# A change to a kernel

A Trainium2 kernel in raw Bass. Each change is traced through the code before it is run; then its result is given, and at the end why.

## The inputs

From the reference program:

~~~python
D_MODEL = 1024
BATCH = 1
SEQ = 256
DEPTH = 2
N_A_LAYERS = DEPTH // 2
N_B_LAYERS = DEPTH - N_A_LAYERS
CONV_WIDTH = 3
SB_HEADS = 16
SB_HEAD_DIM = D_MODEL // SB_HEADS
Q_BLOCK = 128
PEER_HEADS = 8
PEER_N_KEYS = 128
PEER_N_EXPERTS = PEER_N_KEYS * PEER_N_KEYS
PEER_KEY_DIM = 128
PEER_QUERY_DIM = 2 * PEER_KEY_DIM
PEER_TOPK = 16
TOKEN_CHUNK = 128
RMS_EPS = 1e-6
kernel_name = "yoco_shortconv_stickbreaking_peer"
_drawn_inputs = setup_inputs
def setup_inputs(seed: int = 0) -> dict:
    key = jax.random.key(seed)
    ks = jax.random.split(key, 16)
    D = D_MODEL
    f32 = jnp.float32
    nrm = lambda k, shape, s: jax.random.normal(k, shape, f32) * s
    return {
        "x": nrm(ks[0], (BATCH, SEQ, D), 1.0),
        "norm_mix": 1.0 + nrm(ks[1], (DEPTH, D), 0.02),
        "norm_ffn": 1.0 + nrm(ks[2], (DEPTH, D), 0.02),
        "conv_w_in": nrm(ks[3], (N_A_LAYERS, D, 3 * D), D ** -0.5),
        "conv_kernel": nrm(ks[4], (N_A_LAYERS, CONV_WIDTH, D), CONV_WIDTH ** -0.5),
        "conv_w_out": nrm(ks[5], (N_A_LAYERS, D, D), D ** -0.5),
        "norm_kv": 1.0 + nrm(ks[6], (D,), 0.02),
        "w_kv": nrm(ks[7], (D, 2 * SB_HEADS * SB_HEAD_DIM), D ** -0.5),
        "attn_w_q": nrm(ks[8], (N_B_LAYERS, D, SB_HEADS * SB_HEAD_DIM), D ** -0.5),
        "attn_w_o": nrm(ks[9], (N_B_LAYERS, SB_HEADS * SB_HEAD_DIM, D), D ** -0.5),
        "peer_w_query": nrm(ks[10], (DEPTH, D, PEER_HEADS * PEER_QUERY_DIM), D ** -0.5),
        "peer_subkeys": nrm(ks[11], (DEPTH, PEER_HEADS, 2, PEER_N_KEYS, PEER_KEY_DIM), PEER_KEY_DIM ** -0.5),
        "peer_u": nrm(ks[12], (DEPTH, PEER_N_EXPERTS, D), D ** -0.5),
        "peer_v": nrm(ks[13], (DEPTH, PEER_N_EXPERTS, D), PEER_HEADS ** -0.5),
        "norm_final": 1.0 + nrm(ks[14], (D,), 0.02),
    }
def setup_inputs(seed=0):
    import zlib
    import numpy as np
    out = dict(_drawn_inputs(seed))
    spreads = {}
    factors = {'norm_kv': 3.89, 'norm_final': 2.877}
    for name, (base, spread) in spreads.items():
        noise = np.random.default_rng([zlib.crc32(name.encode()), seed]).standard_normal(out[name].shape)
        drawn = base * np.exp(spread * noise) if base else spread * noise
        out[name] = __import__('jax').numpy.asarray(drawn.astype(out[name].dtype))
    for name, factor in factors.items():
        out[name] = (out[name] * factor).astype(out[name].dtype)
    return out
~~~

## The kernel

This version passes the check below. Parts that the changes do not touch are left out, as marked.

~~~python
from contextlib import ExitStack
import concourse.bass as bass
from concourse import mybir
F32 = mybir.dt.float32
U32 = mybir.dt.uint32
ALU = mybir.AluOpType
ACT = mybir.ActivationFunctionType
AX_X = mybir.AxisListType.X
P = 128
EPS = 1e-6
FOUND = -3.0e38
MASKED = -1.0e4
COLS = 256
W_RING = 3
# ... lines 15 to 17 left out
GROUP = 8
def trunk(nc, x, norm_mix, norm_ffn, conv_w_in, conv_kernel, conv_w_out, norm_kv, w_kv,
          attn_w_q, attn_w_o, peer_w_query, peer_subkeys, peer_u, peer_v, norm_final, out):
    _, T, D = x.shape
    LAYERS, HEADS, _, KEYS, KD = peer_subkeys.shape
    EXPERTS = peer_u.shape[1]
    TAPS = conv_kernel.shape[1]
    CH = T // P
    KT = D // P
# ... lines 27 to 29 left out
    NH = CH * HEADS
    STEPS = LAYERS * NH
    GROUPS = TOPK // GROUP
# ... lines 33 to 35 left out
    NB = D // COLS
    BY_DVE = GROUP // 2
    SLOTS = HEADS * GROUPS
    fills, FILL = [], {}
    turn = {"block": [0, 1], "side": [2, 3]}
    def fill(by, bank, *name):
        if bank in turn:
            turn[bank].reverse()
# ... lines 44 to 86 stand in the diff
        halves.append(name)
    def fills_of_pair(c, m, bank):
        half_block("queries", c, m)
# ... lines 90 to 95 left out
    PAIRS_OF_HEADS = HEADS // 2
    assert NB == 4 and SLOTS == 16 and PAIRS_OF_HEADS == 4
    for c in range(CH):
        if c == 1:
# ... lines 100 to 105 stand in the diff
        fill("act", 1, "qry", c, 0)
        fills_of_logits(c, 0)
# ... lines 108 to 137 left out
        for half in range(2):
# ... lines 139 to 142 left out
        for half in range(2):
# ... lines 144 to 155 left out
    def nth(n):
        by = fills[n][0]
        return sum(f[0] == by for f in fills[:n + 1])
    blocks, BLOCK, freed_by = [], {}, []
# ... lines 160 to 163 left out
    def stream_whole(w, col, filled, *name):
        stream(w, KT, col, ("bank", FILL[filled]), *name)
    def stream_halves(w, col, used, *name):
        stream(w, (0, KT // 2), col, ("half", HALF[used]), *name, 0)
# ... lines 168 to 174 stand in the diff
        stream_whole(conv_w_out[0], q * COLS, ("out0", q // 2), "out0", q)
    for hd in range(HEADS):
        stream_whole(peer_w_query[0], hd * COLS, ("query", 0, 1, hd), "query", 0, hd)
    def stream_pair(c, m, last=None):
# ... lines 179 to 198 left out
            stream_pair(c, m)
    stream_pair(1, 2)
# ... lines 201 to 207 stand in the diff
        if BLOCK["out", 0] <= m < BLOCK["out", 0] + W_KEPT:
            w_slot.append(KEPT + m - BLOCK["out", 0])
        elif m >= BLOCK["queries", 1, 0, 0]:
# ... lines 211 to 219 left out
    with ExitStack() as ctx:
        def sb(name, shape, dt=F32):
            return ctx.enter_context(nc.sbuf_tensor(name, shape, dt))
        def sem(name):
            return ctx.enter_context(nc.semaphore(name))
        ident = sb("ident", [P, P])
        keep = sb("keep", [P, P])
        hide = sb("hide", [P, P])
# ... lines 228 to 240 stand in the diff
        subT = sb("subT", [P, 2 * HEADS, KEYS])
        scores = sb("scores", [P, NH, 2 * KEYS])
# ... lines 243 to 256 left out
        gate_sum = sb("gate_sum", [P, 2])
        gate_inv = sb("gate_inv", [P, 2])
# ... lines 259 to 268 stand in the diff
        kvT, mixT = xT[:, :, 0:P], xT[:, :, P:T]
        def work(c, part):
            a = scores[:, c * HEADS + part * HEADS // 2:c * HEADS + (part + 1) * HEADS // 2, :]
# ... lines 272 to 277 left out
        flat = rows[:, :, :].rearrange("p s d -> p (s d)")
        w_place = [wring[:, j] for j in range(W_RING)] + [
# ... lines 280 to 286 stand in the diff
        conv_u = by_group(spare[:, :])
        conv_halo = sb("conv_halo", [P, NB, 2, TAPS - 1])
        gatedT = value[:, :, :].rearrange("p c (k t) -> p (c k) t", t=T)
# ... lines 290 to 296 left out
        xn_near = ctx.enter_context(nc.psum_tensor("xn_near", [P, 2, 512], F32))
        banks = ctx.enter_context(nc.psum_tensor("banks", [P, 4, 512], F32))
# ... lines 299 to 305 stand in the diff
        v_landed = [sem(f"v_landed{j}") for j in range(V_SLOTS)]
        bank_done = sem("bank_done")
        half_done = sem("half_done")
        bank_read = {"act": sem("bank_read_by_act"), "dve": sem("bank_read_by_dve")}
        dve_step = sem("dve_step")
        act_step = sem("act_step")
        squares = sem("squares")
        means = sem("means")
        estimates = sem("estimates")
        normed = sem("normed")
        expert_ready = sem("expert_ready")
        top_ready = sem("top_ready")
        gate_done = sem("gate_done")
        slot_clear = sem("slot_clear")
        search_clear = sem("search_clear")
        dot_done = sem("dot_done")
        gelu_done = sem("gelu_done")
        coef_ready = sem("coef_ready")
        diag_ready = sem("diag_ready")
        v_used = sem("v_used")
        chunk_added = sem("chunk_added")
        out_done = sem("out_done")
        out_added = sem("out_added")
        log_done = sem("log_done")
        soft_ready = sem("soft_ready")
        expo_ready = sem("expo_ready")
        weight_ready = sem("weight_ready")
        stream_ready = sem("stream_ready")
        stored = sem("stored")
        block = ctx.enter_context(nc.Block())
        def query_slot(layer, c, hd):
            return QUERY_SLOT[c, hd]
        def wait_filled(eng, *name):
            eng.wait_ge(bank_done, FILL[name] + 1)
        def wait_read(eng, *name):
            n = FILL[name]
            eng.wait_ge(bank_read[fills[n][0]], nth(n))
        def wait_input(eng, norm, c):
            if norm == "mix0":
                eng.wait_ge(x_loaded[c], 16)
            elif norm == "ffn0" and c == 0:
                eng.wait_ge(out_added, 2)
            elif norm == "ffn0":
                wait_read(eng, "out0", 1)
# ... lines 350 to 353 left out
            else:
                eng.wait_ge(chunk_added, CH * (norm == "final") + c + 1)
        def wide(at, n):
            return at.rearrange("p k n -> p (k n)").rearrange("p (k n) -> p k n", n=n)
        def wait_freed(eng, m):
            by, n = freed_by[m]
            eng.wait_ge(half_done if by == "half" else bank_done, n + 1)
        def normed_count(norm, c):
# ... lines 362 to 375 stand in the diff
                at = w_place[w_slot[m]]
                if col is None:
                    sp.dma_start(at.rearrange("p k n -> p (k n)").rearrange("p (k n) -> p k n", n=KD),
                                 w.rearrange("h s n d -> n (h s) d")).then_inc(w_landed[w_slot[m]], 16)
                else:
                    k, count = (0, KT) if rows == KT else rows
                    n = KT * COLS // count
                    sp.dma_start(wide(at, n),
                                 w.rearrange("(k p) n -> p k n", p=P)[:, k:k + count, col:col + n]).then_inc(w_landed[w_slot[m]], 16)
            for c in range(CH):
                sp.wait_ge(normed, normed_count("final", c))
                sp.dma_start(out[0, c * P:(c + 1) * P, :], xn[:, :]).then_inc(stored, 16)
            sp.wait_ge(stored, 16 * CH)
        @block.gpsimd
        def _(pool):
            nc.gpsimd.memset(ident[:], 0.0).then_inc(consts, 1)
# ... lines 392 to 403 left out
            nc.gpsimd.affine_select(out=later[:], in_=later[:], compare_op=ALU.is_ge, fill=0.0, base=0,
                                    pattern=[[-1, P]], channel_multiplier=1).then_inc(consts, 1)
# ... lines 406 to 414 stand in the diff
                    pool.wait_ge(expert_ready, n + 1)
                    pool.sem_inc(slot_clear, 1)
                    for g in range(GROUPS):
                        for j in range(GROUP):
                            if not (isinstance(n, int) and n == 0 and g == 0):
                                pool.wait_ge(dot_done, GROUP * (GROUPS * n + g - 1) + j + 1)
                                pool.sem_inc(slot_clear, 1)
# ... lines 422 to 427 left out
                        for j in range(GROUP):
# ... lines 429 to 432 left out
                            else:
                                pool.wait_ge(v_used, TOPK * n + k - V_SLOTS + 1)
                                pool.sem_inc(slot_clear, 1)
# ... lines 436 to 442 left out
        def _(pe):
            taken = [0]
            halved = [0]
            def take(*name):
                bank = open_bank(*name)
                close(*name)
                return bank
# ... lines 450 to 456 left out
            def open_bank(*name):
                n = FILL[name]
                before = [f for f in range(n) if fills[f][1] == fills[n][1]]
                if before:
                    pe.wait_ge(bank_read[fills[before[-1]][0]], nth(before[-1]))
                return banks[:, fills[n][1], :]
            def weights_of(*name):
                m = BLOCK[name]
                pe.wait_ge(w_landed[w_slot[m]], 16 * (before_in_slot(m)[1] + 1))
                return w_place[w_slot[m]]
            def to_features(bank, w, xt, tokens):
                for s in range(2):
                    for k in range(KT):
                        last = nc.tensor.matmul(bank[:, s * tokens:(s + 1) * tokens], w[:, k, s * P:(s + 1) * P], xt[:, k, :],
                                                start=(k == 0), stop=(k == KT - 1))
                last.then_inc(bank_done, 1)
# ... lines 473 to 517 left out
            def out_half(c, half):
                bank = take("out0", half) if c else sums[:, half, :]
                for q in range(2):
                    last = to_tokens(bank[:, q * COLS:(q + 1) * COLS], weights_of("out0", 2 * half + q),
                                     gatedT[:, :, c * P:(c + 1) * P])
                last.then_inc(bank_done if c else out_done, 1)
            def transpose_norm(norm, c):
                pe.wait_ge(normed, normed_count(norm, c))
                for half in range(2):
                    bank = take("turn", norm, c, half)
                    for q in range(4):
                        k = 4 * half + q
                        last = nc.tensor.transpose(bank[:, q * P:(q + 1) * P], normed_at(norm, c)[:, k * P:(k + 1) * P], ident[:])
                    last.then_inc(bank_done, 1)
            def query(layer, c, hd):
                to_features(take("query", layer, c, hd), weights_of("query", layer, hd), xT[:, :, c * P:(c + 1) * P], P)
            def score(layer, c, hd):
                wait_read(pe, "query", layer, c, hd)
                bank = take("score", layer, c, hd)
                for p in range(2):
                    last = nc.tensor.matmul(bank[:, p * P:(p + 1) * P], queryT[:, query_slot(layer, c, hd), p, :],
                                            subT[:, 2 * hd + p, :], start=True, stop=True)
                last.then_inc(bank_done, 1)
            def combine(n, b, g, end=TOPK):
                first = isinstance(n, int) and n % HEADS == 0
                if g == 0 and first and n:
                    pe.wait_ge(chunk_added, n // HEADS)
# ... lines 545 to 557 left out
            def transpose_subkeys(layer, quarters=range(2 * HEADS // 4)):
                raw = weights_of("subkeys", layer).rearrange("p k n -> p (k n)")
                for n in quarters:
                    bank = take("subkeys", layer, n)
                    for q in range(4):
# ... lines 563 to 576 stand in the diff
                    for blk in range(1 - c, 2):
                        kc = c - 1 + blk
                        for q in range(2):
                            at, hp = 2 * blk + q, 2 * j + q
# ... lines 581 to 583 left out
                    last.then_inc(bank_done, 1)
            def exponents(c, j):
                pe.wait_ge(soft_ready, NB * c + j + 1)
# ... lines 587 to 596 left out
            def heads_out(c, j):
                pe.wait_ge(weight_ready, NB * c + j + 1)
                bank = take("heads", c, j)
                for e in range(2):
                    for q in range(2):
                        for blk in range(1 - c, 2):
                            hd = 4 * j + 2 * q + e
                            last = nc.tensor.matmul(bank[e * DH:(e + 1) * DH, q * P:(q + 1) * P],
                                                    value[:, c - 1 + blk, hd * DH:(hd + 1) * DH],
                                                    soft[:, e, (2 * blk + q) * P:(2 * blk + q + 1) * P],
                                                    start=(q == 0 and blk == 1 - c), stop=(blk == 1),
                                                    skip_group_check=True)
# ... lines 609 to 619 stand in the diff
                    to_features(take("qry", c, 0), weights_of("qry", c, 0), mixT, P)
                if t == 2:
# ... lines 622 to 672 left out
                if t == 12:
                    transpose_norm("ffn1", c)
                    wait_read(pe, "turn", "ffn1", c, 1)
# ... lines 676 to 680 left out
                if t == 14:
                    query_pair(c, 1)
# ... lines 683 to 726 stand in the diff
                    n = HEADS * (1 + c) + t // GROUPS
                    combine(n, n % 2, t % GROUPS)
# ... lines 729 to 742 left out
            for g in range(GROUPS):
                combine(STEPS - 1, 1, g, TOPK - BY_DVE)
# ... lines 745 to 751 stand in the diff
                steps[0] += 1
                act.wait_ge(act_step, steps[0])
            read_last = [-1]
            def read(name, dst, view=lambda bank: bank, scale=1.0):
                n = FILL[name]
                assert fills[n][0] == "act" and n > read_last[0], name
                read_last[0] = n
                act.wait_ge(bank_done, n + 1)
                nc.scalar.activation(dst, view(banks[:, fills[n][1], :]), ACT.Copy, scale=scale).then_inc(bank_read["act"], 1)
            def by_tokens(bank):
                return bank.rearrange("p (k t) -> p k t", t=P)
            def norm_sums(norm, c):
                wait_input(act, norm, c)
                nc.scalar.activation(normed_at(norm, c), h[:, c, :], ACT.Square, accum_out=stat[:, 0, c:c + 1]).then_inc(squares, 1)
                act.wait_ge(means, normed_count(norm, c))
                own(nc.scalar.activation(stat[:, 2, c:c + 1], stat[:, 1, c:c + 1], ACT.Ln))
                nc.scalar.activation(stat[:, 3, c:c + 1], stat[:, 2, c:c + 1], ACT.Exp, scale=-0.5).then_inc(estimates, 1)
# ... lines 769 to 771 left out
            def turned_norm(norm, c, dst):
                for half in range(2):
                    read(("turn", norm, c, half), dst[:, 4 * half:4 * half + 4, :], by_tokens)
            last_in_slot = [None, None]
            def queries(layer, c, hd):
                slot = query_slot(layer, c, hd)
                if last_in_slot[slot]:
                    wait_filled(act, *last_in_slot[slot])
                last_in_slot[slot] = ("score", layer, c, hd)
                read(("query", layer, c, hd), queryT[:, slot, :, :],
                     lambda bank: bank[:, 0:2 * P].rearrange("p (s t) -> p s t", s=2))
            def scored(layer, c, hd):
                read(("score", layer, c, hd), scores[:, c * HEADS + hd, :], lambda bank: bank[:, 0:2 * KEYS])
            def gates(n, b):
                act.wait_ge(top_ready, n + 1)
                nc.scalar.activation(gate[b][:], top[b][:], ACT.Exp, bias=negmax[:, b:b + 1],
                                     accum_out=gate_sum[:, b:b + 1]).then_inc(gate_done, 1)
            def weigh(n, b, g, part=None):
# ... lines 790 to 795 left out
                act.wait_ge(coef_ready, GROUPS * n + g + 1 + (part or 0))
                for j in js:
                    k = g * GROUP + j
                    if not (isinstance(n, int) and n == 0 and g == 0):
                        act.wait_ge(v_used, TOPK * n + k - GROUP + 1)
                    nc.scalar.activation(diag[:, j, :], ident[:], ACT.Copy, scale=coef[b][:, k:k + 1]).then_inc(diag_ready, 1)
# ... lines 802 to 821 left out
            def weights(c, j):
                wait_read(act, "z", c, j, 1)
                s = soft[:, :, (1 - c) * T:]
                nc.scalar.activation(s, s, ACT.Exp).then_inc(weight_ready, 1)
            def pair_scored(c, m):
# ... lines 827 to 832 stand in the diff
                    read(("gain", c, half), gain[:, half * 512:(half + 1) * 512])
# ... lines 834 to 850 left out
            def mixer_slot(c, t):
# ... lines 852 to 857 stand in the diff
                    key_made(c, 0)
# ... lines 859 to 898 left out
                    gain_made(c)
# ... lines 900 to 950 stand in the diff
                    if c == 1 and t == 0:
# ... lines 952 to 978 left out
        def _(dve):
            done = [0]
# ... lines 981 to 988 left out
            def need_apart(value):
                need(value)
                if not isinstance(value, int):
                    dve.sem_inc(search_clear, 1)
            def norm_stream(norm, c):
                mean, y, r, t = (stat[:, q, c:c + 1] for q in (1, 3, 4, 5))
                dve.wait_ge(squares, normed_count(norm, c))
                nc.vector.tensor_scalar(mean, stat[:, 0, c:c + 1], 1.0 / D, EPS, ALU.mult, ALU.add).then_inc(means, 1)
                dve.wait_ge(estimates, normed_count(norm, c))
                need(mark(nc.vector.tensor_tensor(t, y, y, ALU.mult)))
                need(mark(nc.vector.tensor_tensor(t, t, mean, ALU.mult)))
                need(mark(nc.vector.tensor_scalar(t, t, -0.5, 1.5, ALU.mult, ALU.add)))
                need(mark(nc.vector.tensor_tensor(r, y, t, ALU.mult)))
# ... lines 1002 to 1012 stand in the diff
                    wait_filled(dve, "turn", norm, c, half)
                    for t, (dst, col) in enumerate(outs):
                        g = vecs[:, col + 4 * half:col + 4 * half + 4].unsqueeze(2).to_broadcast([P, 4, P])
                        ins = nc.vector.tensor_tensor(dst[:, 4 * half:4 * half + 4, :],
                                                      bank_of("turn", norm, c, half).rearrange("p (k t) -> p k t", t=P), g, ALU.mult)
                    ins.then_inc(bank_read["dve"], 1)
            def add_mixer(c):
                for half in range(2):
                    at = h[:, c, half * 512:(half + 1) * 512]
                    if c == 0:
                        dve.wait_ge(out_done, half + 1)
                        nc.vector.tensor_tensor(at, sums[:, half, :], at, ALU.add).then_inc(out_added, 1)
                    else:
                        wait_filled(dve, "out0", half)
                        nc.vector.tensor_tensor(at, bank_of("out0", half), at, ALU.add).then_inc(bank_read["dve"], 1)
# ... lines 1028 to 1092 left out
            def step(n, b, chunk, at, layer, look=True, scored=None):
# ... lines 1094 to 1100 left out
                if scored:
                    wait_read(dve, *scored)
# ... lines 1103 to 1107 left out
            def expert_pair(i, chunk, layer, last=False):
                scored = ("scoring", chunk, PAIRS_OF_HEADS - 1)
# ... lines 1110 to 1126 left out
            def softplus(c, j):
                dve.wait_ge(log_done, NB * c + j + 1)
# ... lines 1129 to 1134 left out
            def exponent(c, j):
                dve.wait_ge(expo_ready, NB * c + j + 1)
                if c:
                    nc.vector.tensor_scalar(soft[:, :, 0:T], banks[:, 2:4, 0:T], 0.0, None, ALU.min)
                for e in range(2):
                    nc.vector.scalar_tensor_tensor(out=soft[:, e, T:].rearrange("p (q t) -> p q t", t=P),
                                                   in0=bank_of("z", c, j, e)[:, T:].rearrange("p (q t) -> p q t", t=P),
                                                   scalar=0.0, in1=hide[:].unsqueeze(1).to_broadcast([P, 2, P]),
                                                   op0=ALU.min, op1=ALU.add).then_inc(bank_read["dve"], 1)
            def mixer_slot(c, t):
# ... lines 1145 to 1150 stand in the diff
                if t in (4, 6, 8, 10):
                    exponent(c, (t - 4) // 2)
                if t == 12:
                    for half in range(2):
                        wait_filled(dve, "out", c, half)
                        at = h[:, c, half * 512:(half + 1) * 512]
                        nc.vector.tensor_tensor(at, bank_of("out", c, half), at, ALU.add).then_inc(bank_read["dve"], 1)
# ... lines 1158 to 1171 stand in the diff
                wait_filled(dve, "conv", c, j, 1)
                nc.vector.tensor_tensor(u[:, :, TAPS - 1 + at.start:TAPS - 1 + at.stop], c_bank, conv_h[:, j % 2, :, at],
                                        ALU.mult).then_inc(bank_read["dve"], 1)
                wait_read(dve, "conv", c, j, 1)
                if c == 0:
                    mark(nc.vector.tensor_copy(conv_halo[:, j], u[:, :, P:P + TAPS - 1]))
                elif c == 1:
                    need(mark(nc.vector.tensor_copy(u[:, :, P:P + TAPS - 1], conv_halo[:, j])))
                written = [0, 0]
                for i in range(TAPS):
                    for s in range(2):
                        src = u[:, s, at.start + i:at.stop + i]
                        tap = vecs[:, (3 + i) * KT + 2 * j + s:(3 + i) * KT + 2 * j + s + 1]
                        if i == 0:
                            written[s] = mark(nc.vector.tensor_scalar(y[:, s, :], src, tap, None, ALU.mult))
                        else:
                            need(written[s])
                            written[s] = mark(nc.vector.scalar_tensor_tensor(out=y[:, s, :], in0=src, scalar=tap, in1=y[:, s, :],
                                                                             op0=ALU.mult, op1=ALU.add))
                need(written[1])
# ... lines 1192 to 1217 stand in the diff
                for t in range(SLOTS):
                    hd = t // GROUPS
                    n = HEADS * (1 + c) + hd
                    b = n % 2
                    if t % GROUPS == 0:
                        if hd + 1 < HEADS:
                            step(n, b, chunk, n + 1 - NH * c, c,
                                 scored=("scoring", 0, (hd + 1) // 2) if c else ("score", 0, 1, hd + 1))
# ... lines 1226 to 1238 left out
            for k in range(TOPK - BY_DVE, TOPK):
                if k == TOPK - 2:
                    add_chunk(STEPS - 1, 1, TOPK - BY_DVE)
                    dve.wait_ge(chunk_added, CH * LAYERS)
# ... lines 1243 to 1248 left out
            dve.sem_inc(stream_ready, 1)
# ... lines 1250 to 1252 left out
def kernel(**inputs):
# ... lines 1254 to 1259 left out
    for name in _INS:
        a = _np.ascontiguousarray(inputs[name])
        arrays[f"in_{name}"] = a
        args.append(nc.dram_tensor(f"in_{name}", a.shape, _mybir.dt.from_np(a.dtype), kind="ExternalInput").ap())
    shape = inputs["x"].shape
    args.append(nc.dram_tensor("out_stream", shape, _mybir.dt.float32, kind="ExternalOutput").ap())
# ... lines 1266 to 1268 left out
~~~

## The check

Each version is built for the chip and then run in the instruction-level simulator with its race detector on. The run must end, and the outputs must be finite and agree with the reference within bounds. A version can fail by a data race, a semaphore race, a deadlock, NaN or inf, wrong values, a read of memory that it has not written, or a refusal by the build. The simulator fills memory that was never written with NaN and refuses most reads of bytes that still belong to an earlier tile.

## Change 1, to the kernel above

~~~diff
--- before.py
+++ after.py
@@ -44,43 +44,62 @@
             bank = turn[bank][1]
         FILL[name] = len(fills)
         fills.append((by, bank))
-    fill("act", "side", "vectors")
-    for c in range(CH):
-        for half in range(2):
-            fill("dve", (2 + half, half)[c], "turn", "mix0", c, half)
     PARTS = ((2, "act"), (1, "dve"), (0, "dve"))
-    BOTH = 1
+    LATER = [1, 2, 3, 0]
     def fills_of_conv(c, j, parts=PARTS):
         for part, by in parts:
             fill(by, "block", "conv", c, j, part)
     def fills_of_query(layer, c, hd):
         fill("act", "block", "query", layer, c, hd)
         fill("act", "side", "score", layer, c, hd)
+    fill("act", "side", "vectors")
     for j in range(NB):
-        fills_of_conv("both" if j < BOTH else 0, j)
-    fills_of_conv(1, BOTH, PARTS[:1])
+        if j < CH:
+            for half in range(2):
+                fill("dve", "side", "turn", "mix0", j, half)
+        fills_of_conv(0, j)
+    EARLY = LATER[0]
+    fill("act", 0, "conv", 1, EARLY, 2)
+    fill("dve", 1, "conv", 1, EARLY, 1)
     for q in range(2 * HEADS // 4):
-        fill("act", (2, 3, 0, 1)[q], "subkeys", 0, q)
+        fill("act", (2, 3, 0, 2)[q], "subkeys", 0, q)
     for half in range(2):
-        fill("act", 2 + half, "turn", "ffn0", 0, half)
-    fills_of_query(0, 0, 0)
-    for j in range(BOTH, NB):
-        fills_of_conv(1, j, PARTS[j == BOTH:])
-    fills_of_query(0, 0, 1)
-    ASKED = {0: (0, 2), 2: (0, 3), 3: (1, 0), 4: (0, 4), 5: (1, 1), 6: (0, 5), 7: (1, 2), 8: (0, 6), 9: (1, 3),
-             10: (0, 7), 11: (1, 4), 12: (1, 5), 13: (1, 6), 14: (1, 7)}
-    QUERY_SLOT = {asked: i % 2 for i, asked in enumerate([(0, 0), (0, 1)] + [ASKED[t] for t in sorted(ASKED)])}
+        fill("act", (3, 0)[half], "turn", "ffn0", 0, half)
+    fill("act", 2, "query", 0, 0, 0)
+    fill("act", 3, "score", 0, 0, 0)
+    fill("dve", 0, "conv", 1, EARLY, 0)
+    for j, at in ((LATER[1], (2, 3, 2)), (LATER[2], (1, 0, 1))):
+        for (part, by), bank in zip(PARTS, at):
+            fill(by, bank, "conv", 1, j, part)
+    fill("act", 2, "query", 0, 0, 1)
+    fill("act", 3, "score", 0, 0, 1)
+    AT_ONCE = (0, 2)
+    ASKED = {2: (0, 3), 4: (0, 4), 5: (1, 0), 6: (0, 5), 7: (1, 1), 8: (0, 6), 9: (1, 2), 10: (0, 7),
+             11: (1, 3), 13: (1, 4), 15: (1, 5)}
+    LAST_ASKED = [(1, 6), (1, 7)]
+    QUERY_SLOT = {asked: i % 2 for i, asked in enumerate([(0, 0), (0, 1), AT_ONCE] + [ASKED[t] for t in sorted(ASKED)] + LAST_ASKED)}
     for t in range(SLOTS):
         if t - 1 in ASKED:
             fill("act", "side", "score", 0, *ASKED[t - 1])
         if t in ASKED:
             fill("act", "block", "query", 0, *ASKED[t])
         if t == 0:
-            for half in range(2):
-                fill("dve", "side", "out0", half)
+            fills_of_conv(1, LATER[3])
+        if t == 1:
+            fill("act", "block", "query", 0, *AT_ONCE)
+        if t in (1, 2):
+            fill("dve", "side", "out0", t - 1)
+        if t == 1:
+            fill("act", "side", "score", 0, *AT_ONCE)
         if t == 2:
             for half in range(2):
+                fill("act", "side", "gain0", half)
+        if t == 4:
+            for half in range(2):
                 fill("act", "side", "turn", "ffn0", 1, half)
+    fill("act", "side", "score", 0, *ASKED[SLOTS - 1])
+    for asked in LAST_ASKED:
+        fill("act", "block", "query", 0, *asked)
     halves, HALF = [], {}
     def half_block(*name):
         HALF[name] = len(halves)
@@ -100,6 +119,9 @@
             fills_of_pair(0, 2, 0)
         for half in range(2):
             fill("dve", 2 + half, "turn", "kv", c, half)
+        if c == 0:
+            for i, asked in enumerate(LAST_ASKED):
+                fill("act", 2 + i, "score", 0, *asked)
         if c == 1:
             fills_of_scoring(0, 2, 2)
         fill("act", 0, "key", c, 0)
@@ -168,7 +190,7 @@
         stream(w, (KT // 2, KT // 2), col, ("bank", FILL[used]), *name, 1)
     for j in range(NB):
         for part, _ in PARTS:
-            stream_whole(conv_w_in[0], part * D + j * COLS, ("conv", "both" if j < BOTH else 1, j, part), "conv", j, part)
+            stream_whole(conv_w_in[0], part * D + j * COLS, ("conv", 1, j, part), "conv", j, part)
         if j == 1:
             stream_whole(peer_subkeys[0], None, ("subkeys", 0, 3), "subkeys", 0)
     for q in range(NB):
@@ -201,7 +223,7 @@
     for kh in range(2):
         BLOCK["queries", 1, 3, kh] = BLOCK["queries", 0, 3, kh]
     KEPT = W_RING + W_EARLY
-    EARLY_SLOTS = [0, 1, 2, 3, 4, 5, 6, 7, 8, 9, 10, 1, 2, 11, 12, 13, 14, 15, 0, 1, 2, 11, 12, 13, 14]
+    EARLY_SLOTS = [1, 2, 18, 0, 17, 3, 16, 4, 5, 6, 7, 8, 9, 11, 12, 13, 14, 15, 0, 1, 2, 11, 12, 13, 14]
     assert len(EARLY_SLOTS) == BLOCK["query", 0, HEADS - 1] + 1 and W_RING == 3 and KEPT == 11
     w_slot, ringed = list(EARLY_SLOTS), 0
     for m in range(len(EARLY_SLOTS), len(blocks)):
@@ -228,13 +250,14 @@
         later = sb("later", [P, P])
         minus1 = sb("minus1", [P, P])
         iota = sb("iota", [P, TOPK], U32)
-        vec_rows = sb("vec_rows", [8 * KT, P])
+        vec_rows = sb("vec_rows", [9 * KT, P])
         vecs = sb("vecs", [P, 48])
-        gain = sb("gain", [P, D])
+        gain_ffnT = sb("gain_ffnT", [P, 2 * D])
+        gain = gain_ffnT[:, 0:D]
+        ffnT = gain_ffnT[:, D:].rearrange("p (k t) -> p k t", t=P)
         h = sb("h", [P, CH, D])
         xn = sb("xn", [P, D])
         xT = sb("xT", [P, KT, T])
-        ffnT = sb("ffnT", [P, KT, P])
         stat = sb("stat", [P, 6, CH])
         wring = sb("wring", [P, W_RING, KT, COLS])
         wkept = sb("wkept", [P, W_KEPT, KT, COLS])
@@ -259,10 +282,11 @@
         dots = [sb(f"dots{b}", [P, TOPK]) for b in range(2)]
         gelu = [sb(f"gelu{b}", [P, TOPK]) for b in range(2)]
         coef = [sb(f"coef{b}", [P, TOPK]) for b in range(2)]
-        diag = sb("diag", [P, GROUP, P])
+        soft_diag = sb("soft_diag", [P, 2 * GROUP * P])
+        diag = soft_diag[:, 0:GROUP * P].rearrange("p (j k) -> p j k", k=P)
         keyT = sb("keyT", [P, KT, T])
         value = sb("value", [P, CH, D])
-        soft = sb("soft", [P, 2, 4 * P])
+        soft = soft_diag[:, GROUP * P:].rearrange("p (e k) -> p e k", e=2)
         spare = sb("spare", [P, 4 * (T + TAPS - 1)])
         notlog = spare[:, 0:8 * P].rearrange("p (e k) -> p e k", e=2)
         queryT = soft[:, :, 0:2 * P].rearrange("p b (s t) -> p b s t", t=P)
@@ -280,7 +304,10 @@
             flat[:, j * KT * COLS:(j + 1) * KT * COLS].rearrange("p (k n) -> p k n", n=COLS) for j in range(W_EARLY)]
         assert W_EARLY * KT * COLS == (U_SLOTS + V_SLOTS) * D
         w_place += [wkept[:, j] for j in range(W_KEPT)]
-        w_place.append(scores[:, HEADS:, :].rearrange("p a k -> p (a k)").rearrange("p (k n) -> p k n", n=COLS))
+        for half in (scores[:, HEADS:, :], scores[:, :HEADS, :]):
+            w_place.append(half.rearrange("p a k -> p (a k)").rearrange("p (k n) -> p k n", n=COLS))
+        for both in (soft_diag, gain_ffnT):
+            w_place.append(both[:, :].rearrange("p (k n) -> p k n", n=COLS))
         by_group = lambda a: a.rearrange("p (g s t) -> p g s t", g=2, s=2)
         conv_h = by_group(keyT[:, 0:KT // 2, :].rearrange("p k t -> p (k t)"))
         conv_y = by_group(keyT[:, KT // 2:, :].rearrange("p k t -> p (k t)"))
@@ -299,7 +326,7 @@
         def bank_of(*name):
             return banks[:, fills[FILL[name]][1], :]
         x_loaded = [sem(f"x_loaded{c}") for c in range(CH)]
-        vec_loaded, gain_loaded = map(sem, ("vec_loaded", "gain_loaded"))
+        vec_loaded, gain_spread = map(sem, ("vec_loaded", "gain_spread"))
         consts = sem("consts")
         w_landed = [sem(f"w_landed{j}") for j in range(len(w_place))]
         u_landed = [sem(f"u_landed{j}") for j in range(U_SLOTS)]
@@ -362,14 +389,16 @@
             return NORM_ORDER.index((norm, c)) + 1
         @block.sync
         def _(sp):
-            for c in range(CH):
-                sp.dma_start(h[:, c, :], x[0, c * P:(c + 1) * P, :]).then_inc(x_loaded[c], 16)
+            sp.dma_start(h[:, 0, :], x[0, 0:P, :]).then_inc(x_loaded[0], 16)
             sp.dma_start(vec_rows[0:2 * KT, :], norm_mix.rearrange("l (k p) -> (l k) p", p=P)).then_inc(vec_loaded, 16)
             sp.dma_start(vec_rows[2 * KT:3 * KT, :], norm_kv.rearrange("(k p) -> k p", p=P)).then_inc(vec_loaded, 16)
             sp.dma_start(vec_rows[6 * KT:7 * KT, :], norm_ffn[1].rearrange("(k p) -> k p", p=P)).then_inc(vec_loaded, 16)
             sp.dma_start(vec_rows[7 * KT:8 * KT, :], norm_final.rearrange("(k p) -> k p", p=P)).then_inc(vec_loaded, 16)
+            sp.dma_start(vec_rows[8 * KT:9 * KT, :], norm_ffn[0].rearrange("(k p) -> k p", p=P)).then_inc(vec_loaded, 16)
             sp.dma_start(vec_rows[3 * KT:6 * KT, :], conv_kernel[0].rearrange("t (k p) -> (t k) p", p=P)).then_inc(vec_loaded, 16)
             for m, (w, rows, col) in enumerate(blocks):
+                if m == 2:
+                    sp.dma_start(h[:, 1, :], x[0, P:T, :]).then_inc(x_loaded[1], 16)
                 before, _ = before_in_slot(m)
                 if before is not None:
                     wait_freed(sp, before)
@@ -406,9 +435,10 @@
             u_table = peer_u.rearrange("l e d -> (l e) d")
             v_table = peer_v.rearrange("l e d -> (l e) d")
             def early_weights_used(row):
-                slot = W_RING + row // 2
-                wait_freed(pool, max(m for m in range(len(blocks)) if w_slot[m] == slot))
-                pool.sem_inc(slot_clear, 1)
+                held = [m for m in range(len(blocks)) if w_slot[m] == W_RING + row // 2]
+                if held:
+                    wait_freed(pool, held[-1])
+                    pool.sem_inc(slot_clear, 1)
             def gather_pair(i):
                 for b in range(2):
                     n = 2 * i + b
@@ -563,14 +593,15 @@
                         r = 4 * n + q
                         last = nc.tensor.transpose(bank[:, q * P:(q + 1) * P], raw[:, r * KD:(r + 1) * KD], ident[:])
                     last.then_inc(bank_done, 1)
+            def spread_half(bank, norm, half):
+                for q in range(4):
+                    r = norm * KT + 4 * half + q
+                    last = nc.tensor.matmul(bank[:, q * P:(q + 1) * P], ident[0:9 * KT, r:r + 1].to_broadcast([9 * KT, P]),
+                                            vec_rows[:, :], start=True, stop=True)
+                return last
             def spread_gain(c):
                 for half in range(2):
-                    bank = take("gain", c, half)
-                    for q in range(4):
-                        r = (6 + c) * KT + 4 * half + q
-                        last = nc.tensor.matmul(bank[:, q * P:(q + 1) * P], ident[0:8 * KT, r:r + 1].to_broadcast([8 * KT, P]),
-                                                vec_rows[:, :], start=True, stop=True)
-                    last.then_inc(bank_done, 1)
+                    spread_half(take("gain", c, half), 6 + c, half).then_inc(bank_done, 1)
             def logits(c, j):
                 for e in range(2):
                     bank, r = take("z", c, j, e), slice(e * DH, (e + 1) * DH)
@@ -609,11 +640,18 @@
                 last.then_inc(bank_done, 1)
             def mixer_slot(c, t):
                 if t == 0:
-                    if c == 1:
+                    if c == 0:
+                        score(0, *ASKED[SLOTS - 1])
+                        for asked in LAST_ASKED:
+                            query(0, *asked)
+                    else:
                         query_pair(0, 2)
                     transpose_norm("kv", c)
                 if t == 1:
                     wait_read(pe, "turn", "kv", c, 1)
+                    if c == 0:
+                        for asked in LAST_ASKED:
+                            score(0, *asked)
                     if c == 1:
                         score_pair(0, 2)
                     to_features(take("key", c, 0), weights_of("key", c, 0), kvT, P)
@@ -683,44 +721,55 @@
                 if t == 15:
                     score_pair(c, 1)
             pe.wait_ge(consts, 10)
-            pe.wait_ge(vec_loaded, 16 * 5)
+            pe.wait_ge(vec_loaded, 16 * 6)
             bank = take("vectors")
             nc.tensor.transpose(bank[:, 0:48], vec_rows[0:48, :], ident[0:48, 0:48]).then_inc(bank_done, 1)
-            for c in range(CH):
-                transpose_norm("mix0", c)
-            wait_read(pe, "turn", "mix0", CH - 1, 1)
+            for half in range(2):
+                spread_half(xn_near[:, half, :], 8, half).then_inc(gain_spread, 1)
             def conv_group(c, j, parts=PARTS):
-                xt, n = (xT, T) if c == "both" else (xT[:, :, c * P:(c + 1) * P], P)
                 for part, _ in parts:
-                    to_features(take("conv", c, j, part), weights_of("conv", j, part), xt, n)
+                    to_features(take("conv", c, j, part), weights_of("conv", j, part), xT[:, :, c * P:(c + 1) * P], P)
             for j in range(NB):
-                conv_group("both" if j < BOTH else 0, j)
+                if j < CH:
+                    transpose_norm("mix0", j)
+                if j == 0:
+                    wait_read(pe, "turn", "mix0", 0, 1)
+                conv_group(0, j)
             wait_read(pe, "conv", 0, NB - 1, 0)
             for half in range(2):
                 out_half(0, half)
-            conv_group(1, BOTH, PARTS[:1])
+            conv_group(1, LATER[0], PARTS[:2])
             transpose_subkeys(0)
             transpose_norm("ffn0", 0)
             wait_read(pe, "turn", "ffn0", 0, 1)
             query(0, 0, 0)
             score(0, 0, 0)
-            for j in range(BOTH, NB):
-                conv_group(1, j, PARTS[j == BOTH:])
+            conv_group(1, LATER[0], PARTS[2:])
+            for j in LATER[1:3]:
+                conv_group(1, j)
             query(0, 0, 1)
             score(0, 0, 1)
             for t in range(SLOTS):
                 combine(t // GROUPS, (t // GROUPS) % 2, t % GROUPS)
                 if t - 1 in ASKED:
                     score(0, *ASKED[t - 1])
-                if t == 3:
+                if t == 5:
                     wait_read(pe, "turn", "ffn0", 1, 1)
                 if t in ASKED:
                     query(0, *ASKED[t])
                 if t == 0:
-                    wait_read(pe, "conv", 1, NB - 1, 0)
+                    conv_group(1, LATER[3])
+                if t == 1:
+                    query(0, *AT_ONCE)
+                if t in (1, 2):
+                    wait_read(pe, "conv", 1, LATER[-1], 0)
+                    out_half(1, t - 1)
+                if t == 1:
+                    score(0, *AT_ONCE)
+                if t == 2:
                     for half in range(2):
-                        out_half(1, half)
-                if t == 2:
+                        spread_half(take("gain0", half), 8, half).then_inc(bank_done, 1)
+                if t == 4:
                     transpose_norm("ffn0", 1)
             for c in range(CH):
                 for t in range(SLOTS):
@@ -745,7 +794,6 @@
             assert taken[0] == len(fills) and halved[0] == len(halves)
         @block.scalar
         def _(act):
-            act.dma_start(gain[:], norm_ffn[0].partition_broadcast(P)).then_inc(gain_loaded, 16)
             steps = [0]
             def own(ins):
                 ins.then_inc(act_step, 1)
@@ -827,6 +875,9 @@
                 read(("scoring", c, m), pair_at(c, m))
             def pair_queried(c, m):
                 read(("queries", c, m), pair_at(c, m))
+            def first_gain_made():
+                for half in range(2):
+                    read(("gain0", half), gain[:, half * 512:(half + 1) * 512])
             def gain_made(c):
                 act.wait_ge(normed, normed_count(*(("ffn0", 1), ("ffn1", 1))[c]))
                 for half in range(2):
@@ -852,6 +903,15 @@
                 if t == 0:
                     nc.scalar.preload_act_table_set("natural_log_exp_and_others")
                     norm_sums("kv", c)
+                    if c == 0:
+                        queries(0, *ASKED[SLOTS - 1])
+                if t == 1 and c == 0:
+                    scored(0, *ASKED[SLOTS - 1])
+                    for asked in LAST_ASKED:
+                        queries(0, *asked)
+                if t == 2 and c == 0:
+                    for asked in LAST_ASKED:
+                        scored(0, *asked)
                 if t == 1 and c == 1:
                     pair_queried(0, 2)
                 if t == 2:
@@ -900,51 +960,52 @@
                 if t == 15:
                     pair_queried(c, 1)
             nc.scalar.preload_act_table_set("natural_log_exp_and_others")
-            for c in range(CH):
-                norm_sums("mix0", c)
+            norm_sums("mix0", 0)
             act.wait_ge(consts, 10)
             read(("vectors",), vecs[:, :], lambda bank: bank[:, 0:48])
+            norm_sums("mix0", 1)
             def conv_group(c, j):
-                at = slice(0, T) if c == "both" else slice(c * P, (c + 1) * P)
-                n = at.stop - at.start
-                read(("conv", c, j, 2), conv_h[:, j % 2, :, at],
-                     lambda bank: bank[:, 0:2 * n].rearrange("p (s t) -> p s t", s=2))
+                read(("conv", c, j, 2), conv_h[:, j % 2, :, c * P:(c + 1) * P],
+                     lambda bank: bank[:, 0:2 * P].rearrange("p (s t) -> p s t", s=2))
             for j in range(NB):
                 if j >= 2:
-                    wait_read(act, "conv", "both" if j - 2 < BOTH else 0, j - 2, 1)
-                conv_group("both" if j < BOTH else 0, j)
+                    wait_read(act, "conv", 0, j - 2, 1)
+                conv_group(0, j)
             norm_sums("ffn0", 0)
-            conv_group(1, BOTH)
+            conv_group(1, LATER[0])
             turned_subkeys(0)
             turned_norm("ffn0", 0, xT[:, :, 0:P])
             queries(0, 0, 0)
             scored(0, 0, 0)
-            for j in range(BOTH + 1, NB):
-                if j >= BOTH + 2:
-                    wait_read(act, "conv", 1, j - 2, 1)
-                conv_group(1, j)
-                if j == BOTH + 1:
-                    gates(0, 0)
+            conv_group(1, LATER[1])
+            gates(0, 0)
+            wait_read(act, "conv", 1, LATER[0], 1)
+            conv_group(1, LATER[2])
+            queries(0, 0, 1)
             weigh(0, 0, 0)
-            queries(0, 0, 1)
             scored(0, 0, 1)
+            wait_read(act, "conv", 1, LATER[1], 1)
+            conv_group(1, LATER[3])
             for t in range(SLOTS):
                 n, g = t // GROUPS, t % GROUPS
+                if t == 2:
+                    queries(0, *AT_ONCE)
+                    scored(0, *AT_ONCE)
                 if t - 2 in ASKED:
                     scored(0, *ASKED[t - 2])
                 if t > 0:
                     weigh(n, n % 2, g)
                 if t - 1 in ASKED:
                     queries(0, *ASKED[t - 1])
-                if t == 3:
+                if t == 5:
                     turned_norm("ffn0", 1, xT[:, :, P:T])
                 if g == 0:
                     gates(n + 1, 1 - n % 2)
-                if t == 1:
+                if t == 3:
+                    first_gain_made()
                     nc.scalar.preload_act_table_set("natural_log_exp_and_others")
                     act.wait_ge(dot_done, 1)
                     norm_sums("ffn0", 1)
-            scored(0, *ASKED[SLOTS - 2])
             for c in range(CH):
                 for t in range(SLOTS):
                     n = HEADS * (1 + c) + t // GROUPS
@@ -1002,11 +1063,15 @@
                 if norm in ("mix0", "kv"):
                     nc.vector.tensor_scalar(normed_at(norm, c), h[:, c, :], r, None, ALU.mult).then_inc(normed, 1)
                 else:
-                    if norm == "ffn0":
-                        dve.wait_ge(gain_loaded, 16)
+                    by = gain
+                    if (norm, c) == ("ffn0", 0):
+                        dve.wait_ge(gain_spread, 2)
+                        by = xn_near[:, :, :].rearrange("p a d -> p (a d)")
+                    elif norm == "ffn0":
+                        wait_read(dve, "gain0", 1)
                     else:
                         wait_read(dve, "gain", norm == "final", 1)
-                    nc.vector.scalar_tensor_tensor(out=xn[:, :], in0=h[:, c, :], scalar=r, in1=gain[:],
+                    nc.vector.scalar_tensor_tensor(out=xn[:, :], in0=h[:, c, :], scalar=r, in1=by,
                                                    op0=ALU.mult, op1=ALU.mult).then_inc(normed, 1)
             def turned_norm(norm, c, outs):
                 for half in range(2):
@@ -1145,6 +1210,8 @@
                 if t == 0:
                     norm_stream("kv", c)
                 if t == 1:
+                    if c == 0:
+                        wait_filled(dve, "query", 0, *LAST_ASKED[-1])
                     turned_norm("kv", c, [(kvT, 2 * KT), (mixT, KT)])
                 if t in (3, 5, 7, 9):
                     softplus(c, (t - 3) // 2)
@@ -1158,14 +1225,12 @@
                     norm_stream("ffn1", c)
             for b in range(2):
                 mark(nc.vector.memset(conv_u[:, b, :, 0:TAPS - 1], 0.0))
-            for c in range(CH):
-                norm_stream("mix0", c)
+            norm_stream("mix0", 0)
             wait_read(dve, "vectors")
-            for c in range(CH):
-                turned_norm("mix0", c, [(xT[:, :, c * P:(c + 1) * P], 0)])
+            turned_norm("mix0", 0, [(xT[:, :, 0:P], 0)])
+            norm_stream("mix0", 1)
             def conv_group(c, j):
-                at = slice(0, T) if c == "both" else slice(c * P, (c + 1) * P)
-                n = at.stop - at.start
+                at, n = slice(c * P, (c + 1) * P), P
                 u, y = conv_u[:, j % 2], conv_y[:, j % 2, :, at]
                 c_bank, b_bank = (bank_of("conv", c, j, part)[:, 0:2 * n].rearrange("p (s t) -> p s t", s=2) for part in (1, 0))
                 wait_read(dve, "conv", c, j, 2)
@@ -1192,26 +1257,31 @@
                 wait_filled(dve, "conv", c, j, 0)
                 nc.vector.tensor_tensor(gatedT[:, 2 * j:2 * j + 2, at], b_bank, y, ALU.mult).then_inc(bank_read["dve"], 1)
             for j in range(NB):
-                conv_group("both" if j < BOTH else 0, j)
+                conv_group(0, j)
+                if j == 0:
+                    turned_norm("mix0", 1, [(xT[:, :, P:T], 0)])
             add_mixer(0)
             norm_stream("ffn0", 0)
             wait_read(dve, "score", 0, 0, 0)
             find_experts(0, 0, 0, 0)
-            for j in range(BOTH, NB - 1):
+            for j in LATER[:2]:
                 conv_group(1, j)
             near(0)
             dot_group(0, 0, 0)
-            conv_group(1, NB - 1)
             coefficients(0, 0, 0)
+            conv_group(1, LATER[2])
             wait_read(dve, "score", 0, 0, 1)
             find_experts(1, 1, 1, 0)
+            conv_group(1, LATER[3])
             second_group(0, 0)
-            add_mixer(1)
-            norm_stream("ffn0", 1)
             for n in range(1, HEADS):
-                before = done[0]
+                if n > 1:
+                    before = done[0]
                 step(n, n % 2, 0, n + 1, 0, scored=("score", 0, *((0, n + 1) if n + 1 < HEADS else (1, 0))))
                 second_group(n, n % 2)
+                if n == 1:
+                    add_mixer(1)
+                    norm_stream("ffn0", 1)
             per = 2 * (done[0] - before)
             for c in range(CH):
                 chunk = 1 - c
~~~

### Trace

1. Hunks in order.
 - Fill plan: conv is split into chunk 0 for all j, then chunk 1 in order LATER = [1,2,3,0]. Queries, out0, the new gain0 and the last two queries move. PSUM banks 0-3.
 - Mixer fills: LAST_ASKED scores on banks 2 and 3, after the kv turn.
 - Conv weights are freed by ("conv",1,j,part). EARLY_SLOTS is rewritten.
 - SBUF: vec_rows becomes 72 rows, gain and ffnT share gain_ffnT, diag and soft share soft_diag, and three weight places are added.
 - gain_spread replaces gain_loaded. SP gets a sixth vector load, and h chunk 1 is loaded at m == 2.
 - Pool: an early slot may have no holder.
 - PE: spread_half, mixer slots 0 and 1, prologue and asked loop.
 - ACT: gain DMA dropped, first_gain_made, new order of reads.
 - DVE: ffn0 gain from xn_near or gain, new conv order, add_mixer(1) moved to n == 1.

2. Weight places. KEPT = 11, and the old list put a query weight in 15, so W_KEPT = 4: kept 11-14, scores' second half 15, first half 16, soft_diag 17, gain_ffnT 18. Each holds 2048 floats = KT*COLS (8*256, 2*8*128, 2*1024). Blocks number 6 conv, 1 subkeys, 6 conv, 4 out0, 8 query = 25, and the list has 25 entries. m0-m5 go to 1,2,18,0,17,3; subkeys to 16; convs 2 and 3 to 4-9; out0 to 11-14; queries to 15,0,1,2,11-14. The assert holds.

3. Who overwrites the new places?
 - Place 17 holds conv j=1 part 1, last used by `conv_group(1, LATER[0], PARTS[:2])`. The first write over it is queryT, in queries(0,0,0), after a later PE fill's bank_done. The Trainium skill (TensorE) says matmuls complete in program order, so that count covers the earlier use. diag comes later still.
 - Place 16 is subkeys; scored(0,0,0) follows transpose_subkeys on PE.
 - Place 18 is conv j=0 part 0, last used in conv_group(1,0) at t=0. gain is written after gain0 is filled at t=2. ffnT belongs to the later ffn1 work.
 - Place 15 is freed by query(0,1,0) at t=5, and the first chunk-1 score is (1,0), read after it.

4. Does SP lock on reused places? m18 waits conv(1,1,2), before query(0,0,1). m19 and m20 wait conv(1,0,2) and conv(1,0,1) at t=0; queries 2 and 3 come at t=1 and t=2. m21 and m22 wait out0 half 0 (t=1); m23 and m24 wait half 1 (t=2). Their queries come at t=4,6,8,10. Every release precedes its use in PE order.

5. Early rows. Place 10 has no holder now; `if held:` skips its wait, and nothing streams there. U rows 0-7 sit in places 3-6 (conv(1,1,0) and conv(1,2,*)), V rows in 7-10. PE finishes all these before its first combine, so the gather is released.

6. Vector rows. Six loads make 96 and PE waits `16 * 6`. Rows 0-16, 16-24, 24-48, 48-56, 56-64, 64-72 cover all 72. spread_half(…, 8, half) selects rows 64-71, norm_ffn[0]. The four start=True matmuls per bank use disjoint columns and accumulate nothing.

7. xn_near as a DVE operand: in0 is h in SBUF, in1 is PSUM, so one PSUM input, which the Trainium skill allows. gain_spread reaches 2 after both halves. near(0), which comes later in DVE order, is the next printed step touching that area. For (ffn0,1) DVE waits for gain0's second read.

8. Prologue order. PE: vectors, spreads, turn mix0 0, conv(0,0), turn mix0 1, conv(0,1). ACT: norm 0, vectors, norm 1, conv reads. DVE: norm 0, turn 0, norm 1, conv(0,0), turn 1. ACT's second norm needs DVE past turn 0, which needs PE's first transposes and ACT's read of vectors, and ACT does that read before its second norm. No cycle. PE reads xT chunk 1 only after `wait_read(pe, "conv", 0, NB - 1, 0)`, a later DVE count than turn mix0 1.

9. Reader counts are per engine, so reads must follow fill order. DVE fills: turn 0, conv(0,0), turn 1, conv(0,1..3), conv(1,1), (1,2), (1,3), (1,0), out0 0, out0 1; DVE runs the same sequence. ACT: conv(1,1,2), subkeys, turn, query00, score00, conv(1,2,2), conv(1,3,2), query01, score01, conv(1,0,2), query02, score02, query03, gain0, score03, query04, turn ffn0 1, score04, query10. ACT's loop at t=2..6 gives just that. At the end: score(1,4) at t=15, then query(1,5), score(1,5), queries 6 and 7, scores 6 and 7 in mixer slots 0-2. This matches the fills.

10. Bank waits around chunk 1. conv(1,2) takes 2,3,2; conv(1,3) takes 1,0,1. conv(1,3,0) needs ACT's read of conv(1,3,2), which ACT does after gates(0,0). gates needs find_experts(0), ahead of both on DVE. ACT then reads query01 and runs weigh(0,0,0); DVE's coefficients come before its conv(1,3), so neither waits for the other's later work.

11. t=1 and t=2. Side order: vectors 2, turns 3,2,3,2, out0 0 on 3, score02 on 2, out0 1 on 3, gain0 on 2 and 3. out0 1 must wait for DVE to read out0 0, after second_group(1). Can PE's stall starve that group? Its V release needs combine(1,1,0), which PE issued first at t=2; its coefficients need ACT's weigh at t=3, before ACT asks for gain0. add_mixer(1) then frees bank 3. No cycle.

12. Conv scratch. conv_h pairs by j%2: 1 with 3, 2 with 0. ACT waits conv(1,1,1) before j=3 and conv(1,2,1) before j=0. conv_halo is now written for every j in chunk 0, and restored under `elif c == 1` with a need, before the taps.

13. queryT slots alternate over 16 entries. (1,7) shares slot 1 with (1,5), whose score PE runs first in mixer slot 0. kvT and mixT overwrite xT only after `wait_filled(dve, "query", 0, *LAST_ASKED[-1])`.

14. Mixer start. score(1,5) lands on side bank 2, so the kv transpose waits for ACT's read in slot 1. ACT's weigh(8, g=1) may come before that read; it needs combine(8, g=0), which stands first in PE's printed loop, and DVE's second group. Where DVE and ACT call mixer_slot is left out, so this ordering is not fully visible; no printed line closes a cycle.

15. normed_at is also left out. An alias with soft, diag or ffnT would conflict with the new weight places; nothing printed shows one.

16. Weighing: space is unchanged because the pairs are merged at equal size. The riskiest new access is conv weights inside gain_ffnT; the gain0 fill after conv_group(1, LATER[3]) closes it. No fault was found, and the remaining doubt is the two left-out places in steps 14 and 15. The forecast is a pass.

Verdict before the run: it passes the check (chance of passing: 80 in 100).

### Result

The version passed the check.

## Why change 1 passed

A near version deadlocked:

~~~text
DeadlockException: Deadlock detected!
simulate(): machine quiescent with 22 timeline(s) still parked — deadlock:
  core 0 I-1724: parked on SemWait { wait: SyncWait { sync_type: semaphore, id: 143, ant_name: Some("bank_read_by_dve"), wait_mode: sem_ge_imm, wait_value: Some(21), wait_reg: None }, receive_overhead_ns: 12 }
  core 0 I-5034: parked on SemWait { wait: SyncWait { sync_type: semaphore, id: 151, ant_name: Some("top_ready"), wait_mode: sem_ge_imm, wait_value: Some(3), wait_reg: None }, receive_overhead_ns: 8 }
[cut]
~~~

From that version to this one:

~~~diff
--- before.py
+++ after.py
@@ -74,8 +74,9 @@
     fill("act", 2, "query", 0, 0, 1)
     fill("act", 3, "score", 0, 0, 1)
-    ASKED = {1: (0, 2), 2: (0, 3), 4: (0, 4), 5: (1, 0), 6: (0, 5), 7: (1, 1), 8: (0, 6), 9: (1, 2), 10: (0, 7),
+    AT_ONCE = (0, 2)
+    ASKED = {2: (0, 3), 4: (0, 4), 5: (1, 0), 6: (0, 5), 7: (1, 1), 8: (0, 6), 9: (1, 2), 10: (0, 7),
              11: (1, 3), 13: (1, 4), 15: (1, 5)}
     LAST_ASKED = [(1, 6), (1, 7)]
-    QUERY_SLOT = {asked: i % 2 for i, asked in enumerate([(0, 0), (0, 1)] + [ASKED[t] for t in sorted(ASKED)] + LAST_ASKED)}
+    QUERY_SLOT = {asked: i % 2 for i, asked in enumerate([(0, 0), (0, 1), AT_ONCE] + [ASKED[t] for t in sorted(ASKED)] + LAST_ASKED)}
     for t in range(SLOTS):
         if t - 1 in ASKED:
@@ -85,6 +86,10 @@
         if t == 0:
             fills_of_conv(1, LATER[3])
+        if t == 1:
+            fill("act", "block", "query", 0, *AT_ONCE)
         if t in (1, 2):
             fill("dve", "side", "out0", t - 1)
+        if t == 1:
+            fill("act", "side", "score", 0, *AT_ONCE)
         if t == 2:
             for half in range(2):
@@ -755,7 +760,11 @@
                 if t == 0:
                     conv_group(1, LATER[3])
+                if t == 1:
+                    query(0, *AT_ONCE)
                 if t in (1, 2):
                     wait_read(pe, "conv", 1, LATER[-1], 0)
                     out_half(1, t - 1)
+                if t == 1:
+                    score(0, *AT_ONCE)
                 if t == 2:
                     for half in range(2):
@@ -980,4 +989,7 @@
             for t in range(SLOTS):
                 n, g = t // GROUPS, t % GROUPS
+                if t == 2:
+                    queries(0, *AT_ONCE)
+                    scored(0, *AT_ONCE)
                 if t - 2 in ASKED:
                     scored(0, *ASKED[t - 2])
~~~

The easiest place to break is head 2's score. In ACT's loop at t=2, `gates(n + 1, 1 - n % 2)` is gates(2, 0), which waits `top_ready` 3. DVE produces that in its step for n=1 (the increment itself stands in left-out lines), which waits, by `scored=("score", 0, *((0, n + 1) ...`, for ACT to have read score (0,2). ACT must therefore read it before that gates call. `queries(0, *AT_ONCE)` and `scored(0, *AT_ONCE)` at the top of t=2 do so, and PE fills the bank at t=1, ahead of the second out0 half.

The near version had `1: (0, 2)` in ASKED. ACT would then read the score under `t - 2 in ASKED` at t=3, behind gates(2, 0). ACT waits for DVE, and DVE for ACT. The `top_ready` 3 wait is likely this gates call. The `bank_read_by_dve` 21 wait is likely PE's second out0 half: DVE reads 20 turn and conv banks first, and out0 0 is the 21st, in `add_mixer(1)` behind the stuck step. PE is held up by the cycle, not its origin. DVE's own wait is not in the shown part of the message. The printed code gives the order of each engine's calls, and the Trainium skill (PSUM) gives the deciding rule: the ScalarE and VectorE queues are strict FIFO.

On a chip. No chip run of this version is shown, and a pass in the simulator leaves that open.

The trace in hindsight. The forecast was right. Step 9 decided most: its read order, with (0,2) read at t=2, is what keeps the run alive. But it tested only agreement with the fills. Step 11 checked PE's stall on out0 1 and asked whether second_group could starve, yet never set gates(2, 0) against DVE's wait for score (0,2); step 16 ranked gain_ffnT as riskiest instead. The DVE reads that step 9 lists before out0 count to 20, and the message's 21 fits. Steps 5, 7, 11, 14 and 15 leaned on left-out bodies or definitions (row split, near, second_group, mixer_slot callers, normed_at). The pass settles the doubts of steps 14 and 15 for the simulator only.

To carry over. When a score or query is moved to a later slot of an interleaved schedule, check that the engine reading it out does so before its own wait on a result that another engine derives from that read.
